# A change to a kernel

A Trainium2 kernel in Tile. Each change is traced through the code before it is run; then its result is given, and at the end why.

## The inputs

From the reference program:

~~~python
D_MODEL = 1024
BATCH = 1
SEQ = 256
DEPTH = 2
D_POOL = D_MODEL // 2
POOL_WINDOWS = (2, 4, 8, 16)
N_POOL_GROUPS = len(POOL_WINDOWS)
POOL_GROUP = D_POOL // N_POOL_GROUPS
D_ATTN = D_MODEL // 2
HEAD_DIM = 64
N_HEADS = D_ATTN // HEAD_DIM
DILATED_PATTERNS = ((128, 1), (512, 4), (2048, 16))
Q_BLOCK = 128
D_IN = D_POOL + 3 * D_ATTN
D_FF = 2816
N_EXPERTS = 8
TOP_K = 2
D_FF_EXPERT = 3584
EPS = 1e-6
N_DENSE = (DEPTH + 1) // 2
N_MOE = DEPTH // 2
D_MIX = D_MODEL
N_HEADS_A = 4
N_HEADS_B = 4
N_HEADS_C = D_MIX // HEAD_DIM - N_HEADS_A - N_HEADS_B
ROPE_DIM = HEAD_DIM // 4
ROPE_THETA = 500000.0
MOBA_BLOCK = 256
MOBA_TOPK = 3
DSA_TOPK = 256
IDX_HEADS = 8
IDX_DIM = 64
N_MOD = 9
RMS_EPS = 1e-6
NEG = -1e30
D_IN_2 = sum(SPLIT_SIZES)
_drawn_inputs = setup_inputs
def setup_inputs(seed=0):
    out = dict(first_inputs(seed))
    for name, value in second_inputs(seed + 1).items():
        if name != "x":
            out[name + "_2"] = value
    return out
def setup_inputs(seed=0):
    import zlib
    import numpy as np
    out = dict(_drawn_inputs(seed))
    spreads = {}
    factors = {'b_ada_2': 2.671, 'norm_g_2': 2.771, 'qk_g_2': 8.0, 'out_g_2': 4.263}
    for name, (base, spread) in spreads.items():
        noise = np.random.default_rng([zlib.crc32(name.encode()), seed]).standard_normal(out[name].shape)
        drawn = base * np.exp(spread * noise) if base else spread * noise
        out[name] = __import__('jax').numpy.asarray(drawn.astype(out[name].dtype))
    for name, factor in factors.items():
        out[name] = (out[name] * factor).astype(out[name].dtype)
    return out
~~~

## The kernel

This version passes the check below. Parts that the changes do not touch are left out, as marked.

~~~python
import math
from contextlib import ExitStack
import numpy as np
import concourse.bass as bass
import concourse.bacc as _bacc
import concourse.mybir as mybir
from concourse.tile import TileContext
F32 = mybir.dt.float32
F32R = mybir.dt.float32r
I32 = mybir.dt.int32
AF = mybir.ActivationFunctionType
ALU = mybir.AluOpType
AX = mybir.AxisListType
P = 128
D = 1024
S = 256
KC = D // P
DH = 64
EPS = 1e-6
FF1 = 2816
FFE = 3584
NE = 8
NEG = -float(2.0 ** 100)
MARK = -3.0e38
STOP = None
SKIP = False
# ... lines 27 to 29 left out
FINE_R, FINE_1, FINE_2 = 2, 1, 1
ORDER1 = (("dn", "dn"), ("acc", "trp"), "UcdAV0hgzB1y23ba", (0, 4))
ORDER = "IKOrrAV0fB13WC2SDT"
def _consts():
# ... lines 34 to 51 left out
    tri[:, 1] = np.where(r[None, :] <= r[:, None], 0.0, NEG)
    tri[:, 2] = np.where(r[:, None] >= r[None, :], -1.0, 0.0)
    tri[:, 3] = -1.0
    mk = np.zeros((P, 4, P), np.float32)
    mk[:, 0] = np.where(r[:, None] < r[None, :], NEG * 0.0, NEG)
    mk[:, 1] = 1.0
    mk[:, 2] = np.where(r[:, None] < r[None, :], 1.0, 0.0)
    mk[:, 3] = r[None, :]
    inv = (500000.0 ** (-np.arange(0, 16, 2, dtype=np.float32) / np.float32(16))).astype(np.float32)
    ang = t.astype(np.float32)[:, None] * inv[None, :]
    cos, sin = np.cos(ang).astype(np.float32), np.sin(ang).astype(np.float32)
    rope = np.stack([np.concatenate([cos, cos], 1), np.concatenate([-sin, sin], 1)], 1)
    rope = np.ascontiguousarray(rope.reshape(2, P, 2, 16).transpose(1, 0, 2, 3))
    pri = np.tile((NE - np.arange(NE, dtype=np.float32))[None, None, :], (P, 2, 1))
    return {"k_pool": pool, "k_lnc": lnc, "k_tri": tri, "k_mk": mk, "k_rope": rope, "k_pri": pri}
class K:
    def __init__(self, ctx, tc, a, out):
        self.tc, self.nc, self.a, self.out = tc, tc.nc, a, out
        nc = self.nc
        sb = ctx.enter_context(tc.tile_pool(name="sb", bufs=1))
        ps = ctx.enter_context(tc.tile_pool(name="ps", bufs=1, space=bass.MemoryType.PSUM))
        self.sb, self.ps = sb, ps
        self.dr = ctx.enter_context(tc.tile_pool(name="dr", bufs=1, space=bass.MemoryType.DRAM))
        self.n = 0
        self.bg = []
        self.debt = 0.0
        self.resid = None
        self.fine = 1
        self.half = sb.tile([P, 1], F32, name="half")
        nc.vector.memset(self.half, -0.5)
        self.x = [sb.tile([P, D], F32, name=f"x{t}") for t in range(2)]
        for hf in range(2):
            s = slice(hf * 512, hf * 512 + 512)
            nc.sync.dma_start(self.x[0][:, s], a["x"][0, 0:P, s])
        self.A = self.bc_row(a["norm_mix"][0])
        tri = sb.tile([P, 4, P], F32, name="tri")
        nc.sync.dma_start(tri, a["k_tri"])
        self.ident, self.causal, self.negtri, self.negones = tri[:, 0], tri[:, 1], tri[:, 2], tri[:, 3]
        nc.sync.dma_start(self.x[1], a["x"][0, P:2 * P, :])
        self.tri = tri
    def consts(self):
        nc, sb, a = self.nc, self.sb, self.a
        mk = self.tp([P, 2, P])
        nc.sync.dma_start(mk, a["k_mk"][:, 0:2])
        rr = sb.tile([P, 4, P], F32R, name="rr")
        nc.scalar.activation(rr[:, 0:2], self.tri[:, 0:2], AF.Copy)
        nc.scalar.activation(rr[:, 2:4], mk, AF.Copy)
        self.identr, self.causalr, self.strictr, self.onesr = rr[:, 0], rr[:, 1], rr[:, 2], rr[:, 3]
        self.rope = sb.tile([P, 2, 2, 16], F32, name="rope")
        nc.sync.dma_start(self.rope, a["k_rope"])
        cc = sb.tile([P, KC], F32, name="cc")
        nc.sync.dma_start(cc, a["c_2"].rearrange("o (p k) -> p (o k)", p=P))
        self.sc = sb.tile([P, KC], F32, name="sc")
        nc.scalar.activation(self.sc, cc, AF.Silu)
    def nm(self, s):
        self.n += 1
        return f"{s}_{self.n}"
    def t(self, tag, shape, dt=F32, bufs=1):
        return self.sb.tile(shape, dt, name=self.nm(tag), tag=tag, bufs=bufs)
    def ts(self, shape=(P, 512), dt=F32):
        return self.t("ts", list(shape), dt, TS)
    def tp(self, shape=(P, 512), dt=F32):
        return self.t("tp", list(shape), dt, TP)
    def lt(self, shape=(P, 512), dt=F32):
        return self.t("lt", list(shape), dt, LT)
    def t1(self, shape=(P, 256), dt=F32):
        return self.t("t1", list(shape), dt, T1)
    def h4(self, shape=(P, D), dt=F32):
        return self.t("h4", list(shape), dt, H4)
    def hT(self):
        return self.t("hT", [P, KC, P], F32R, HT)
    def qk(self, shape=(P, 4, S)):
        return self.t("qk", list(shape), F32, QK)
    def row(self):
        return self.t("row", [P, D], F32, ROW)
    def sm(self, n):
        return self.t("sm", [P, n], F32, 16)
    def acc(self):
        return self.ps.tile([P, 512], F32, name=self.nm("acc"), tag="acc", bufs=2)
    def tra(self):
        return self.ps.tile([P, 512], F32, name=self.nm("tra"), tag="tra", bufs=1)
    def trp(self):
        return self.ps.tile([P, 512], F32, name=self.nm("trp"), tag="trp", bufs=1)
    def dn(self):
        return self.ps.tile([P, 512], F32, name=self.nm("dn"), tag="dn", bufs=4)
    def bc_to(self, dst, ap):
        self.nc.sync.dma_start(dst, bass.AP(tensor=ap.tensor, offset=ap.offset, ap=[[0, P], [1, dst.shape[1]]]))
    def bc_row(self, ap):
        r = self.row()
        self.bc_to(r, ap)
        return r
    def run_bg(self, n=1):
        self.debt += n
        n = int(self.debt)
        self.debt -= n
        while n > 0 and self.bg:
            try:
                next(self.bg[0])
                n -= 1
            except StopIteration:
                self.bg.pop(0)
    def drain_bg(self):
        self.debt = 0.0
        self.run_bg(10 ** 9)
        self.debt = 0.0
    def raw(self, shape):
        return self.t("raw", list(shape), F32, RAW)
    def split(self, src, shape):
        nc = self.nc
        hi = self.t("whi", list(shape), F32R, WB)
        lo = self.t("wlo", list(shape), F32R, WB)
        nc.scalar.activation(hi, src, AF.Copy)
        if len(shape) == 2:
            w = D // self.fine
            for c in range(0, D, w):
                nc.vector.tensor_tensor(lo[:, c:c + w], src[:, c:c + w], hi[:, c:c + w], op=ALU.subtract)
        elif self.fine == 1:
            nc.vector.tensor_tensor(lo, src, hi, op=ALU.subtract)
        else:
            w = 2 * shape[2] // self.fine
            for j in range(2):
                for c in range(0, shape[2], w):
                    nc.vector.tensor_tensor(lo[:, j, c:c + w], src[:, j, c:c + w], hi[:, j, c:c + w], op=ALU.subtract)
        return hi, lo
    def load_cols(self, pieces, n):
        nc = self.nc
        res = []
        for h in range(4):
            r = self.raw([P, 2, n])
            o = 0
            for ap in pieces:
                m = ap.shape[1]
                nc.sync.dma_start(r[:, :, o:o + m], ap[h * 256:(h + 1) * 256, :].rearrange("(k p) n -> p k n", p=P))
                o += m
            hi, lo = self.split(r, [P, 2, n])
            res += [(hi[:, 0], lo[:, 0]), (hi[:, 1], lo[:, 1])]
        return res
    def load_rows(self, ap, n):
        res = []
        for c in range(n):
            r = self.raw([P, D])
            self.nc.sync.dma_start(r, ap[c * P:(c + 1) * P, :])
            res.append(self.split(r, [P, D]))
        return res
    def mm3(self, out, l, r, first, last):
        nc = self.nc
        nc.tensor.matmul(out, l[0], r[0], start=first, stop=False)
        nc.tensor.matmul(out, l[0], r[1], start=False, stop=False)
        nc.tensor.matmul(out, l[1], r[0], start=False, stop=last)
    def rstd(self, ss, n):
        nc = self.nc
        ms = self.sm(1)
        if n == 2:
            nc.vector.tensor_scalar(ms, ss[:, 0:1], ss[:, 1:2], EPS, op0=ALU.add, op1=ALU.add)
        else:
            nc.vector.tensor_scalar(ms, ss, EPS, None, op0=ALU.add)
        r = self.sm(1)
        nc.gpsimd.tensor_tensor(r, ms, self.half, op=ALU.pow)
        return r
    def row_rstd(self, src, n, junk):
        w = min(n, 512)
        k = n // w
        ss = self.sm(k)
        for c in range(k):
            s = slice(c * w, (c + 1) * w)
            self.nc.scalar.activation(junk[:, s], src[:, s], AF.Square, scale=1.0 / math.sqrt(n),
                                      accum_out=ss[:, c:c + 1])
        return self.rstd(ss, k)
    def flush(self, tb):
        if self.resid:
            for hf in range(2):
                self.resid(tb, hf)
            if tb:
                self.resid = None
    def norm(self, tb, A, sh=None):
        nc = self.nc
        self.flush(tb)
        h = self.h4()
        rs = self.row_rstd(self.x[tb], D, h)
        for c in range(2):
            s = slice(c * 512, c * 512 + 512)
            nc.vector.scalar_tensor_tensor(h[:, s], self.x[tb][:, s], rs, A[:, s], op0=ALU.mult, op1=ALU.mult)
            if sh is not None:
                nc.vector.tensor_tensor(h[:, s], h[:, s], sh[:, s], op=ALU.add)
        return h
    def transpose_split(self, h, hi, lo, c0, n, tags):
        nc = self.nc
        for j in range(0, n, 4):
            m = min(4, n - j)
            p = tags[(j // 4) % len(tags)]()
            for c in range(m):
                nc.tensor.transpose(p[:, c * P:(c + 1) * P], h[:, (j + c) * P:(j + c + 1) * P], self.ident)
            pv = p[:, :m * P].rearrange("p (c t) -> p c t", t=P)
            d = slice(c0 + j, c0 + j + m)
            nc.scalar.activation(hi[:, d, :], pv, AF.Copy)
            nc.vector.tensor_tensor(lo[:, d, :], pv, hi[:, d, :], op=ALU.subtract)
    def norm_T(self, A, sh=None):
        hT = []
        for tb in range(2):
            h = self.norm(tb, A, sh)
            hi, lo = self.hT(), self.hT()
            self.transpose_split(h, hi, lo, 0, KC, (self.trp, self.tra))
            hT.append((hi, lo))
        return hT
    def proj(self, hT, w, n, evac):
        for tb in range(len(hT)):
            p = self.acc()
            hi, lo = hT[tb]
            for k in range(KC):
                self.mm3(p[:, :n], (hi[:, k], lo[:, k]), w[k], k == 0, k == KC - 1)
            evac(tb, p[:, :n])
    def rows_acc(self, dn, aT, w, first, last):
        n = len(w)
        for tb in range(len(dn)):
            pairs = [(c, hf) for hf in range(2) for c in range(n)] if last else \
                    [(c, hf) for c in range(n) for hf in range(2)]
            for c, hf in pairs:
                s = slice(hf * 512, hf * 512 + 512)
                self.mm3(dn[tb][hf], (aT[tb][0][:, c], aT[tb][1][:, c]), (w[c][0][:, s], w[c][1][:, s]),
                         first and c == 0, last and c == n - 1)
    def add_x(self, tb, hf, p, g=None, f=1.0):
        nc = self.nc
        s = slice(hf * 512, hf * 512 + 512)
        x = self.x[tb][:, s]
        if g is None:
            nc.vector.tensor_tensor(x, p, x, op=ALU.add)
        else:
            t = self.tp()
            nc.vector.scalar_tensor_tensor(t, p, f, g[:, s], op0=ALU.mult, op1=ALU.mult)
            nc.vector.tensor_tensor(x, t, x, op=ALU.add)
    def gated(self, hT, wg, wu, o, n, tb_done, bg=0):
        nc = self.nc
        w = self.load_cols([wg[:, o:o + n]], n)
        sg = []
        def silu(tb, p):
            s = self.tp()
            nc.scalar.activation(s[:, :n], p, AF.Silu)
            sg.append(s)
        self.proj(hT, w, n, silu)
        self.run_bg(bg)
        w = self.load_cols([wu[:, o:o + n]], n)
        def mult(tb, p):
            nc.vector.tensor_tensor(sg[tb][:, :n], p, sg[tb][:, :n], op=ALU.mult)
            tb_done(tb, sg[tb])
        self.proj(hT, w, n, mult)
        self.run_bg(bg)
    def swiglu(self, hT, wg, wu, wd, ff, dn, ntb, bg=0, hook=None, pend=None):
        r = ff % 512
        groups = ([(0, r)] if r else []) + [(o, 512) for o in range(r, ff, 512)]
        def down(item, last):
            aT, o, n, first = item
            w = self.load_rows(wd[o:o + n, :], n // P)
            self.rows_acc(dn, aT, w, first, last)
        for gi, (o, n) in enumerate(groups):
            if gi == 0 and pend is not None:
                continue
            aT = []
            def split(tb, s):
                ah = self.ts([P, 4, P], F32R)
                al = self.ts([P, 4, P], F32R)
                self.transpose_split(s, ah, al, 0, n // P, ((self.trp, self.tra)[tb],))
                aT.append((ah, al))
            self.gated(hT, wg, wu, o, n, split, bg)
            if hook is not None:
                hook(gi)
# ... lines 317 to 320 left out
        down(pend, True)
    def dense_ffn(self, A, sh, wg, wu, wd, g=None, f=1.0, bg=0):
        hT = self.norm_T(A, sh)
        dn = [[self.dn() for _ in range(2)] for _ in range(2)]
        self.swiglu(hT, wg, wu, wd, FF1, dn, 2, bg)
        self.drain_bg()
        g = g() if g else None
        self.resid = lambda tb, hf: self.add_x(tb, hf, dn[tb][hf], g, f)
    def transposes_to(self, src, dst, tb, scale=None):
        nc = self.nc
        n = dst.shape[1]
        p = self.trp()
        for c in range(n):
            nc.tensor.transpose(p[:, c * P:(c + 1) * P], src[:, c * P:(c + 1) * P], self.ident)
        pv = p[:, :n * P].rearrange("p (c t) -> p c t", t=P)
        nc.scalar.activation(dst[:, :, tb * P:(tb + 1) * P], pv, AF.Copy)
    def softmax_pv(self, tb, qT, kT, v, v0, bias, o, stag, ptag):
# ... lines 338 to 341 left out
        pv = ptag()
        den = self.sm(nh)
        order = list(range(0, nh, 2)) + list(range(1, nh, 2))
        per = min(per, nh // 2)
        for h0 in range(0, nh, per):
            hs = per
            sp = stag()
            for i in range(hs):
# ... lines 350 to 354 left out
                bias(c)
            nm = self.sm(hs)
            nc.vector.tensor_reduce(nm, sp[:, :hs * kw].rearrange("p (h k) -> p h k", k=kw), axis=AX.X,
                                    op=ALU.max, negate=True)
            pr = self.ts()
            for i in range(hs):
                c = slice(i * kw, (i + 1) * kw)
                nc.scalar.activation(pr[:, c], sp[:, c], AF.Exp, bias=nm[:, i:i + 1],
                                     accum_out=den[:, order[h0 + i]:order[h0 + i] + 1])
            nb = hs * (tb + 1)
            tp = self.tra()
            for b in range(nb):
                nc.tensor.transpose(tp[:, b * P:(b + 1) * P], pr[:, b * P:(b + 1) * P], self.ident)
            pT = self.ts()
            nc.vector.tensor_copy(pT[:, :nb * P], tp[:, :nb * P])
            for i in range(hs):
                h = order[h0 + i]
                for kb in range(tb + 1):
                    b = i * (tb + 1) + kb
                    nc.tensor.matmul(pv[:, h * DH:(h + 1) * DH], pT[:, b * P:(b + 1) * P],
                                     v[kb][:, v0 + h * DH:v0 + (h + 1) * DH], start=kb == 0, stop=kb == tb)
        rd = self.sm(nh)
        nc.vector.reciprocal(rd, den)
        nc.vector.tensor_tensor(o.rearrange("p (h d) -> p h d", d=DH),
                                pv[:, :nh * DH].rearrange("p (h d) -> p h d", d=DH),
                                rd[:, :, None].to_broadcast([P, nh, DH]), op=ALU.mult)
    def ev_pairs(self, dst):
        nc = self.nc
        def f(tb, p):
            t = self.tp()
            nc.scalar.activation(t[:, 0:256], p[:, 0:256], AF.Copy, scale=0.125)
            nc.scalar.activation(t[:, 256:512], p[:, 256:512], AF.Copy)
            self.transposes_to(t, dst, tb)
        return f
    def mixer1(self, l, A):
# ... lines 390 to 394 left out
        def bias_table():
            if l == 0:
                self.consts()
            lnf = self.tp([P, 384])
            nc.sync.dma_start(lnf, a["k_lnc"])
            nc.scalar.activation(lnh, lnf, AF.Copy)
            nc.vector.tensor_tensor(lnl, lnf, lnh, op=ALU.subtract)
        hT = self.norm_T(A)
        v = [self.lt() for _ in range(2)]
        u = [self.lt() for _ in range(2)]
        o = [self.lt() for _ in range(2)]
        def bias(off, kw):
            def f(c):
                nc.tensor.matmul(c, self.identr, lnh[:, off:off + kw], start=False, stop=False, skip_group_check=True)
                nc.tensor.matmul(c, self.identr, lnl[:, off:off + kw], start=False, stop=True, skip_group_check=True)
            return f
        yT = [(self.hT(), self.hT()) for _ in range(2)]
        q, gains = {}, {}
        def p_qk(hb):
            q[hb] = self.qk()
            c = 512 + hb * 256
            w = self.load_cols([w_in[:, c:c + 256], w_in[:, c + 512:c + 768]], 512)
            self.proj(hT, w, 512, self.ev_pairs(q[hb]))
        def p_to(c, dst):
            w = self.load_cols([w_in[:, c:c + 512]], 512)
            self.proj(hT, w, 512, lambda tb, p: nc.scalar.activation(dst[tb], p, AF.Copy))
        def heads(hb, tb, stag, ptag):
            self.softmax_pv(tb, q[hb], q[hb][:, 2:4], v, hb * 256, bias(tb * P, P * (tb + 1)),
                            o[tb][:, hb * 256:(hb + 1) * 256], stag, ptag)
        def gain(name):
            gains[name] = self.lt()
            self.bc_to(gains[name], a[name][l])
# ... lines 427 to 439 left out
        def row_out(src, name, tb, c0):
            rs = self.row_rstd(src, 512, self.tp())
            nc.vector.scalar_tensor_tensor(src, src, rs, gains[name], op0=ALU.mult, op1=ALU.mult)
            self.transpose_split(src, yT[tb][0], yT[tb][1], c0, 4, (self.tra,))
        def pool_out(tb):
            p = self.trp()
            for g in range(4):
                nc.tensor.matmul(p[:, g * P:(g + 1) * P], q["d"][:, g, tb * P:(tb + 1) * P], q["w"][:, g], start=True,
                                 stop=True)
            z = self.tp()
            nc.vector.tensor_copy(z, p)
            row_out(z, "pool_scale", tb, 0)
# ... lines 452 to 459 left out
        dn = [[self.dn() for _ in range(2)] for _ in range(2)]
# ... lines 461 to 466 left out
    def moe(self, A):
# ... lines 468 to 473 left out
        ones, before, iota = mk[:, 1], mk[:, 2], mk[:, 3]
# ... lines 475 to 481 left out
        for tb in range(2):
            h = self.norm(tb, A)
            hs.append(h)
            hi, lo = self.hT(), self.hT()
            self.transpose_split(h, hi, lo, 0, KC, (self.trp, self.tra))
            hT.append((hi, lo))
            p = self.dn()
            for k in range(KC):
                self.mm3(p[:, :NE], (hi[:, k], lo[:, k]), (wrs[:, 0, k], wrs[:, 1, k]), k == 0, k == KC - 1)
            nc.vector.tensor_copy(lg[:, tb], p[:, :NE])
        for h in hs:
            hi, lo = [self.t("hT", [P, D], F32R, HT) for _ in range(2)]
# ... lines 494 to 496 left out
        def w16(name):
            return self.t(name, [P, 2, NE], F32, 1)
        def w2(name):
            return self.t(name, [P, 2, 1], F32, 1)
        def bc(t):
            return t.to_broadcast([P, 2, NE])
        def top(src, m, oh):
            v = w16("v")
            r = w2("r")
            nc.vector.tensor_reduce(m, src, axis=AX.X, op=ALU.max)
            nc.vector.tensor_tensor(v, src, bc(m), op=ALU.is_equal)
            nc.vector.tensor_tensor(v, v, pri, op=ALU.mult)
            nc.vector.tensor_reduce(r, v, axis=AX.X, op=ALU.max)
            nc.vector.tensor_tensor(oh, v, bc(r), op=ALU.is_equal)
        m1, m2 = w2("m1"), w2("m2")
        oh1, oh2, l2 = w16("oh1"), w16("oh2"), w16("l2")
        top(lg, m1, oh1)
        nc.vector.scalar_tensor_tensor(l2, oh1, MARK, lg, op0=ALU.mult, op1=ALU.add)
        top(l2, m2, oh2)
        e2, g1, g2 = w2("e2"), w2("g1"), w2("g2")
        nc.vector.tensor_tensor(e2, m2, m1, op=ALU.subtract)
        nc.scalar.activation(e2, e2, AF.Exp)
        nc.vector.tensor_scalar(g1, e2, 1.0, None, op0=ALU.add)
        nc.vector.reciprocal(g1, g1)
        nc.vector.tensor_tensor(g2, e2, g1, op=ALU.mult)
        gate, sel, tmp = w16("gate"), w16("sel"), w16("tmp")
        nc.vector.tensor_tensor(gate, oh1, bc(g1), op=ALU.mult)
        nc.vector.tensor_tensor(tmp, oh2, bc(g2), op=ALU.mult)
        nc.vector.tensor_tensor(gate, gate, tmp, op=ALU.add)
        nc.vector.tensor_tensor(sel, oh1, oh2, op=ALU.add)
        p = self.dn()
        nc.tensor.matmul(p[:, 0:NE], before, sel[:, 0], start=True, stop=True)
        nc.tensor.matmul(p[:, NE:2 * NE], before, sel[:, 1], start=True, stop=False)
        nc.tensor.matmul(p[:, NE:2 * NE], ones, sel[:, 0], start=False, stop=True)
        nc.tensor.matmul(p[:, 2 * NE:3 * NE], ones, sel[:, 0], start=True, stop=False)
        nc.tensor.matmul(p[:, 2 * NE:3 * NE], ones, sel[:, 1], start=False, stop=True)
        pos = w16("pos")
        nc.vector.scalar_tensor_tensor(pos, p[:, 0:2 * NE].rearrange("p (b e) -> p b e", e=NE), 1.0, sel,
                                       op0=ALU.add, op1=ALU.mult)
        nc.vector.tensor_scalar(pos, pos, -1.0, None, op0=ALU.add)
        cmax = self.t("cmax", [P, 1], F32, 1)
        nc.vector.tensor_reduce(cmax, p[:, 2 * NE:3 * NE], axis=AX.X, op=ALU.max)
        cnt = self.t("cnt", [P, 1], I32, 1)
        nc.vector.tensor_copy(cnt, cmax)
        def experts(blk):
            if blk:
                posb = self.t("posb", [P, 2, NE], F32, 1)
                nc.vector.tensor_scalar(posb, pos, -float(P * blk), None, op0=ALU.add)
            else:
                posb = pos
            def onehot(e):
                pe = self.t1([P, 2, P], F32R)
                for tb in range(2):
                    nc.vector.tensor_scalar(pe[:, tb], iota, posb[:, tb, e:e + 1], None, op0=ALU.is_equal)
                q = self.tra()
                for tb in range(2):
                    nc.tensor.transpose(q[:, tb * P:(tb + 1) * P], pe[:, tb].bitcast(F32), self.ident)
                pt = self.t1([P, 2, P], F32R)
                nc.scalar.activation(pt, q[:, :2 * P].rearrange("p (b t) -> p b t", t=P), AF.Copy)
                return pe, pt
            def gather(dst, src, pe, tag):
                for j in range(0, dst.shape[1], 4):
                    q = tag()
                    for c in range(4):
                        for tb in range(2):
                            nc.tensor.matmul(q[:, c * P:(c + 1) * P], src[tb][:, (j + c) * P:(j + c + 1) * P],
                                             pe[:, tb], start=tb == 0, stop=tb == 1)
                    nc.scalar.activation(dst[:, j:j + 4, :], q.rearrange("p (c t) -> p c t", t=P), AF.Copy)
            def tokens(pe, tag):
                g = []
                for i in range(2):
                    xg = self.hT()
                    gather(xg, [hr[0][i], hr[1][i]], pe, tag)
                    g.append(xg)
                return tuple(g)
            def prep(e):
                pe, pt = onehot(e)
                return tokens(pe, self.tra), pt
            first = None
            if blk:
                nxt = [prep(0)]
            else:
                pe, pt = onehot(0)
                parts = []
                def split(tb, s):
                    hi, lo = self.ts(dt=F32R), self.ts(dt=F32R)
                    nc.scalar.activation(hi, s, AF.Copy)
                    nc.vector.tensor_tensor(lo, s, hi, op=ALU.subtract)
                    parts.append((hi, lo))
                self.fine = FINE_R
                self.gated(hT, a["moe_wg"][0, 0], a["moe_wu"][0, 0], 0, 512, split)
                self.fine = 1
                nxt = [(tokens(pe, self.dn), pt)]
                aT = []
                for i in range(2):
                    d = self.ts([P, 4, P], F32R)
                    gather(d, [parts[0][i], parts[1][i]], pe, self.tra)
                    aT.append(d)
                first = ([tuple(aT)], 0, 512, True)
            for e in range(NE):
                xg, pt = nxt[0]
                def hook(gi):
                    if gi == 3 and e + 1 < NE:
                        nxt[0] = prep(e + 1)
                dn = [[self.dn() for _ in range(2)]]
                self.swiglu([xg], a["moe_wg"][0, e], a["moe_wu"][0, e], a["moe_wd"][0, e], FFE, dn, 1, hook=hook,
                            pend=None if e else first)
                for hf in range(2):
                    s = slice(hf * 512, hf * 512 + 512)
                    yh = self.ts(dt=F32R)
                    yl = self.ts(dt=F32R)
                    nc.scalar.activation(yh, dn[0][hf], AF.Copy)
                    nc.vector.tensor_tensor(yl, dn[0][hf], yh, op=ALU.subtract)
                    for tb in range(2):
                        q = self.tra()
                        nc.tensor.matmul(q, pt[:, tb], yh, start=True, stop=False)
                        nc.tensor.matmul(q, pt[:, tb], yl, start=False, stop=True)
                        x = self.x[tb][:, s]
                        nc.vector.scalar_tensor_tensor(x, q, gate[:, tb, e:e + 1], x, op0=ALU.mult, op1=ALU.add)
        experts(0)
        n = nc.values_load(cnt[0:1, 0:1], min_val=0, max_val=S)
        with tc.If(n > P):
            experts(1)
    def ada(self, l, i, seg, key, mode):
        nc, a = self.nc, self.a
        w = a["w_ada_2"][l].rearrange("(p k) n -> p k n", k=KC)[:, :, seg * D:(seg + 1) * D]
        acc = self.h4()
        for k in range(KC):
            r = self.raw([P, D])
            nc.sync.dma_start(r, w[:, k, :])
            if k == 0:
                nc.vector.tensor_scalar(acc, r, self.sc[:, 0:1], None, op0=ALU.mult)
            else:
                nc.vector.scalar_tensor_tensor(acc, r, self.sc[:, k:k + 1], acc, op0=ALU.mult, op1=ALU.add)
            if k < KC - 1:
                yield
        dst = self.rows[l, i, key] = self.dr.tile([1, D], F32, name=self.nm("mod"), tag=self.nm("mod"))
        row = acc[0:1, :]
        b = self.raw([1, D])
        g = self.raw([1, D]) if mode == "scale" else None
        nc.sync.dma_start(b, a["b_ada_2"][l:l + 1, seg * D:(seg + 1) * D])
        if mode == "scale":
            nc.sync.dma_start(g, a["norm_g_2"][l, i:i + 1])
        for hf in range(2):
            s = slice(hf * 512, hf * 512 + 512)
            hi = self.tp(dt=F32R)
            lo = self.tp(dt=F32R)
            nc.scalar.activation(hi, acc[:, s], AF.Copy)
            nc.vector.tensor_tensor(lo, acc[:, s], hi, op=ALU.subtract)
            p = self.tra()
            nc.tensor.matmul(p, self.onesr, hi, start=True, stop=False)
            nc.tensor.matmul(p, self.onesr, lo, start=False, stop=True)
            nc.vector.tensor_tensor(row[:, s], p[0:1, :], b[:, s], op=ALU.add)
            if mode == "scale":
                nc.vector.scalar_tensor_tensor(row[:, s], row[:, s], 1.0, g[:, s], op0=ALU.add, op1=ALU.mult)
        nc.sync.dma_start(dst, row)
        yield
    def mod_row(self, l, i, key):
        return self.bc_row(self.rows[l, i, key][0])
    def head_norm(self, src, nh, gain_ap, dst):
        nc = self.nc
        sq = self.tp() if nh > 4 else self.t1()
        nc.scalar.activation(sq[:, :nh * DH], src, AF.Square, scale=0.125)
        ms, rs, t = self.sm(nh), self.sm(nh), self.sm(nh)
        nc.vector.tensor_reduce(ms, sq[:, :nh * DH].rearrange("p (h d) -> p h d", d=DH), axis=AX.X, op=ALU.add)
        nc.vector.tensor_scalar(ms, ms, EPS, None, op0=ALU.add)
        with self.tc.issue_after(self.pre):
            nc.scalar.activation(t, ms, AF.Ln)
            nc.scalar.activation(rs, t, AF.Exp, scale=-0.5)
        nc.vector.tensor_tensor(t, rs, rs, op=ALU.mult)
        nc.vector.tensor_tensor(t, t, ms, op=ALU.mult)
        nc.vector.tensor_scalar(t, t, -0.5, 1.5, op0=ALU.mult, op1=ALU.add)
        nc.vector.tensor_tensor(rs, rs, t, op=ALU.mult)
        d3 = dst.rearrange("p (h d) -> p h d", d=DH)
        nc.vector.tensor_tensor(d3, src.rearrange("p (h d) -> p h d", d=DH),
                                rs[:, :, None].to_broadcast([P, nh, DH]), op=ALU.mult)
        gain_ap(dst)
    def do_rope(self, x3, nh, tb):
        nc = self.nc
        cs = self.rope[:, tb, 0][:, None, :].to_broadcast([P, nh, 16])
        sn = self.rope[:, tb, 1]
        u = self.t("rp", [P, 8, 16], F32, 2)[:, :nh]
        w = self.t("rp", [P, 8, 16], F32, 2)[:, :nh]
        nc.vector.tensor_tensor(w[:, :, 0:8], x3[:, :, 8:16], sn[:, None, 0:8].to_broadcast([P, nh, 8]), op=ALU.mult)
        nc.vector.tensor_tensor(w[:, :, 8:16], x3[:, :, 0:8], sn[:, None, 8:16].to_broadcast([P, nh, 8]), op=ALU.mult)
        nc.vector.tensor_tensor(u, x3[:, :, 0:16], cs, op=ALU.mult)
        nc.vector.tensor_tensor(x3[:, :, 0:16], u, w, op=ALU.add)
    def mixer2(self, l, A, sh, g2):
        nc, a = self.nc, self.a
        w_in = a["w_in_2"][l]
        self.fine = FINE_2
        qkg = self.t("qkg", [P, 4, DH], F32, 1)
        src = a["qk_g_2"][l]
        nc.sync.dma_start(qkg, bass.AP(tensor=src.tensor, offset=src.offset, ap=[[0, P], [DH, 4], [1, DH]]))
        nc.vector.tensor_scalar(qkg[:, 0:4:2], qkg[:, 0:4:2], 0.125, None, op0=ALU.mult)
        og = self.bc_row(a["out_g_2"][l])
        hT = self.norm_T(A, sh)
        oT = []
        self.pre = None
        def copy(t, p):
            act = nc.scalar.activation(t, p, AF.Copy)
            if self.pre is None:
                with self.tc.issue_after(act.ins):
                    self.pre = nc.scalar.preload_act_table_set("natural_log_exp_and_others").ins
        def finish(tb, c0, src):
            def gain(dst):
                nc.vector.tensor_tensor(dst, dst, og[:, c0 * P:(c0 + 2) * P], op=ALU.mult)
            on = self.t1([P, 256])
            self.head_norm(src, 4, gain, on)
            self.transpose_split(on, oT[tb][0], oT[tb][1], c0, 2, (self.tra,))
        kiT = self.lt([P, 1, S])
        vb = self.lt([P, 2, 256])
        vb = [vb[:, 0], vb[:, 1]]
        wi = [self.sm(8) for _ in range(2)]
        def ev_qi(tb, p):
            t = self.tp()
            copy(t, p)
            self.do_rope(t.rearrange("p (h d) -> p h d", d=DH), 8, tb)
            self.transposes_to(t, q["i"], tb)
        def ev_vb(tb, p):
            copy(vb[tb], p[:, 0:256])
            nc.vector.tensor_copy(wi[tb], p[:, 320:328])
            t = self.tp([P, P])
            nc.scalar.activation(t[:, 0:64], p[:, 256:320], AF.Copy)
            self.do_rope(t[:, 0:64].rearrange("p (h d) -> p h d", d=DH), 1, tb)
            nc.vector.tensor_copy(t[:, 64:128], t[:, 0:64])
            self.transposes_to(t, kiT, tb)
        br = [None, None]
        brs = self.lt([P, 2, S], F32R)
        def select(tb):
            kw = P * (tb + 1)
# ... lines 728 to 730 left out
            for h0 in range(0, 8, per):
                sp = self.dn()
                for i in range(per):
                    h = order[h0 + i]
# ... lines 735 to 739 left out
                for i in range(per):
                    h = order[h0 + i]
                    ri = r[:, i * kw:(i + 1) * kw]
                    if h == 0:
                        if tb:
                            nc.vector.tensor_scalar(sc[:, 0:P], ri[:, 0:P], wi[tb][:, 0:1], 0.0, op0=ALU.mult,
                                                    op1=ALU.add)
                        nc.vector.scalar_tensor_tensor(sc[:, kw - P:kw], ri[:, kw - P:kw], wi[tb][:, 0:1], self.causal,
                                                       op0=ALU.mult, op1=ALU.add)
                    else:
                        nc.vector.scalar_tensor_tensor(sc[:, :kw], ri, wi[tb][:, h:h + 1], sc[:, :kw], op0=ALU.mult,
                                                       op1=ALU.add)
                yield
            m8 = self.sm(8)
            for _ in range(8):
                nc.vector.max(m8, sc[:, :kw])
# ... lines 756 to 761 left out
        def both():
            yield from select(0)
            yield from select(1)
        sel = both()
        def run_sel(n):
            for _ in range(n):
                next(sel, None)
        def ev_qk(dst, gi):
            def f(tb, p):
                t = self.tp()
                t3 = t.rearrange("p (h d) -> p h d", d=DH)
                def gain(d):
                    d4 = d.rearrange("p (a h d) -> p a h d", a=2, d=DH)
                    for i in range(2):
                        nc.vector.tensor_tensor(d4[:, i], d4[:, i],
                                                qkg[:, gi + i][:, None, :].to_broadcast([P, 4, DH]), op=ALU.mult)
                copy(t, p)
                self.head_norm(t, 8, gain, t)
                self.do_rope(t3, 8, tb)
                self.transposes_to(t, dst, tb)
            return f
        def attend(tb, qk, v, bias, c0):
            o = self.t1([P, 256])
            self.softmax_pv(tb, qk, qk[:, 2:4], v, 0, bias, o, self.dn, self.dn)
            finish(tb, c0, o)
        def stick(hb, qk, ztag, ptag):
            pv = ptag()
            for h in range(4):
                lo = (h % 2) * DH
                qh, kh = qk[lo:lo + DH, h // 2], qk[lo:lo + DH, 2 + h // 2]
                z = ztag()
                kw = dict(skip_group_check=True)
# ... lines 794 to 799 left out
                with self.tc.issue_after(self.pre):
                    nc.scalar.activation(e, e, AF.Exp, scale=-1.0)
                    nc.scalar.activation(e, e, AF.Ln, bias=1.0)
                nc.vector.scalar_tensor_tensor(e, z[:, :384], 0.0, e, op0=ALU.max, op1=ALU.add)
                nc.tensor.matmul(z[:, 0:256], self.negtri, e[:, 0:256], start=False, stop=False, **kw)
                nc.tensor.matmul(z[:, 128:256], self.negones, e[:, 256:384], start=False, stop=False, **kw)
                nc.tensor.matmul(z[:, 256:384], self.negtri, e[:, 256:384], start=False, stop=True, **kw)
                am = self.ts([P, 384])
                nc.scalar.activation(am, z[:, :384], AF.Exp)
                hv = slice(hb * 256 + h * DH, hb * 256 + (h + 1) * DH)
                o0, o1 = pv[:, h * DH:(h + 1) * DH], pv[:, 256 + h * DH:256 + (h + 1) * DH]
                nc.tensor.matmul(o0, am[:, 0:128], vc[0][:, hv], start=True, stop=True)
# ... lines 812 to 816 left out
        def proj_c(hb):
            qk = self.qk()
            c = 2120 + hb * 256
            w = self.load_cols([w_in[:, c:c + 256], w_in[:, c + 512:c + 768]], 512)
            self.proj(hT, w, 512, self.ev_pairs(qk))
            return qk
        va = self.lt([P, 2, 256])
        va = [va[:, 0], va[:, 1]]
        vc = [self.lt() for _ in range(2)]
        q = {}
        def p_index():
            q["i"] = self.qk()
            w = self.load_cols([w_in[:, 1536:2048]], 512)
            self.proj(hT, w, 512, ev_qi)
        def p_key():
            w = self.load_cols([w_in[:, 1280:1536], w_in[:, 2048:2120]], 328)
            self.proj(hT, w, 328, ev_vb)
        def p_qk(key, gi):
            q[key] = self.qk()
            w = self.load_cols([w_in[:, 384 * gi:384 * gi + 512]], 512)
            self.proj(hT, w, 512, ev_qk(q[key], gi))
        def p_va():
            w = self.load_cols([w_in[:, 512:768]], 256)
            self.proj(hT, w, 256, lambda tb, p: copy(va[tb], p))
        def p_vc():
            w = self.load_cols([w_in[:, 3144:3656]], 512)
            self.proj(hT, w, 512, lambda tb, p: copy(vc[tb], p))
        def outs():
            for _ in range(2):
                oT.append((self.hT(), self.hT()))
        def att_a(tb):
            kw = P * (tb + 1)
            def bias(c):
                nc.tensor.matmul(c[:, kw - P:kw], self.identr, self.causalr, start=False, stop=True,
                                 skip_group_check=True)
            attend(tb, q["a"], va, bias, 0)
        def att_b(tb):
            kw = P * (tb + 1)
            def bias(c):
                nc.tensor.matmul(c, self.identr, br[tb][:, :kw], start=False, stop=True, skip_group_check=True)
            attend(tb, q["b"], vb, bias, 2)
        def p_c(hb):
            q[hb] = proj_c(hb)
        steps = {"A": lambda: p_qk("a", 0), "B": lambda: p_qk("b", 2), "I": p_index, "K": p_key, "V": p_va, "W": p_vc,
                 "O": outs, "0": lambda: att_a(0), "1": lambda: att_a(1), "2": lambda: att_b(0), "3": lambda: att_b(1),
                 "C": lambda: p_c(0), "D": lambda: p_c(1), "S": lambda: stick(0, q[0], self.dn, self.dn),
                 "T": lambda: stick(1, q[1], self.acc, self.trp), "f": lambda: run_sel(100), "s": lambda: run_sel(SEL),
                 "r": lambda: run_sel(2)}
        for c in ORDER:
            steps[c]()
        dn = [[self.dn() for _ in range(2)] for _ in range(2)]
        order = [(0, 4), (4, 4)]
        for i, (c, n) in enumerate(order):
            w = self.load_rows(a["w_out_2"][l][c * P:(c + n) * P, :], n)
            t = [(oT[tb][0][:, c:c + n], oT[tb][1][:, c:c + n]) for tb in range(2)]
            self.rows_acc(dn, t, w, i == 0, i == 1)
        self.fine = 1
        g2 = g2()
        self.resid = lambda tb, hf: self.add_x(tb, hf, dn[tb][hf], g2)
    def final(self):
        for tb in range(2):
            for hf in range(2):
                if self.resid:
                    self.resid(tb, hf)
                s = slice(hf * 512, hf * 512 + 512)
                self.nc.sync.dma_start(self.out[0, tb * P:(tb + 1) * P, s], self.x[tb][:, s])
    def rows_for(self, l, i, what):
        for w in what:
            seg, mode = {"A": (3 * i + 1, "scale"), "s": (3 * i, "shift"), "g": (3 * i + 2, "gate")}[w]
            self.bg.append(self.ada(l, i, seg, w, mode))
    def stop(self, s):
        return STOP is not None and STOP == s
    def main(self):
        nc, a = self.nc, self.a
        st = 0
        self.rows = {}
        self.rows_for(0, 0, "Asg")
        for l in range(0 if SKIP else 2):
            self.mixer1(l, self.bc_row(a["norm_mix"][l]) if l else self.A)
            if self.stop(st):
                return self.final()
            st += 1
            A = self.bc_row(a["norm_ffn"][l])
            if l == 0:
                self.dense_ffn(A, None, a["ffn_wg"][0], a["ffn_wu"][0], a["ffn_wd"][0], bg=BG0)
            else:
                self.moe(A)
            if self.stop(st):
                return self.final()
            st += 1
        if SKIP:
            st = 4
            self.consts()
        fn = self.bc_row(a["final_norm"])
        for tb in range(2):
            self.flush(tb)
            rs = self.row_rstd(self.x[tb], D, self.h4())
            nc.vector.scalar_tensor_tensor(self.x[tb], self.x[tb], rs, fn, op0=ALU.mult, op1=ALU.mult)
        if self.stop(st):
            return self.final()
        st += 1
        for l in range(2):
            for i in range(3):
                self.drain_bg()
                if i == 0:
                    self.rows_for(l, 1, "Asg")
                    self.rows_for(l, 2, "As")
                elif i == 2:
                    self.rows_for(l, 2, "g")
                    if l == 0:
                        self.rows_for(1, 0, "Asg")
                A, sh = self.mod_row(l, i, "A"), self.mod_row(l, i, "s")
                if i == 1:
                    self.mixer2(l, A, sh, lambda: self.mod_row(l, i, "g"))
                else:
                    j = i // 2
                    self.dense_ffn(A, sh, a["ffn_w1_2"][l, j], a["ffn_w3_2"][l, j], a["ffn_w2_2"][l, j],
                                   lambda: self.mod_row(l, i, "g"), 0.5, BG1)
                if self.stop(st):
                    self.drain_bg()
                    return self.final()
                st += 1
        self.final()
def kernel(**inputs):
    from concourse.bass_utils import run_bass_kernel_spmd
    nc = _bacc.Bacc("TRN2", target_bir_lowering=False, num_devices=1)
    arrays = {k: np.ascontiguousarray(np.asarray(v)) for k, v in inputs.items()}
    arrays.update(_consts())
    aps = {k: nc.dram_tensor(k, v.shape, mybir.dt.from_np(v.dtype), kind="ExternalInput").ap()
           for k, v in arrays.items()}
    out = nc.dram_tensor("out", (1, S, D), F32, kind="ExternalOutput").ap()
    with TileContext(nc) as tc:
        with ExitStack() as ctx:
            K(ctx, tc, aps, out).main()
    r = run_bass_kernel_spmd(nc, [arrays], core_ids=[0])
    return r.results[0]["out"]
~~~

## The check

Each version is built for the chip and then run in the instruction-level simulator with its race detector on. The run must end, and the outputs must be finite and agree with the reference within bounds. A version can fail by a data race, a semaphore race, a deadlock, NaN or inf, wrong values, a read of memory that it has not written, or a refusal by the build. The simulator fills memory that was never written with NaN and refuses most reads of bytes that still belong to an earlier tile. Tile gives a tile its slot at its first write; tiles of one tag take their slots in the order in which the code first writes them, while other ready work may be reordered; a deadlock over slots is found when the kernel is built.

## Change 1, to the kernel above

~~~diff
--- before.py
+++ after.py
@@ -76,6 +76,8 @@
         self.bg = []
         self.debt = 0.0
         self.resid = None
+        self.source = None
+        self.w0 = None
         self.fine = 1
         self.half = sb.tile([P, 1], F32, name="half")
         nc.vector.memset(self.half, -0.5)
@@ -173,16 +175,18 @@
                 for c in range(0, shape[2], w):
                     nc.vector.tensor_tensor(lo[:, j, c:c + w], src[:, j, c:c + w], hi[:, j, c:c + w], op=ALU.subtract)
         return hi, lo
-    def load_cols(self, pieces, n):
-        nc = self.nc
+    def fetch_cols(self, pieces, n, h):
+        r = self.raw([P, 2, n])
+        o = 0
+        for ap in pieces:
+            m = ap.shape[1]
+            self.nc.sync.dma_start(r[:, :, o:o + m], ap[h * 256:(h + 1) * 256, :].rearrange("(k p) n -> p k n", p=P))
+            o += m
+        return r
+    def load_cols(self, pieces, n, ahead=None):
         res = []
         for h in range(4):
-            r = self.raw([P, 2, n])
-            o = 0
-            for ap in pieces:
-                m = ap.shape[1]
-                nc.sync.dma_start(r[:, :, o:o + m], ap[h * 256:(h + 1) * 256, :].rearrange("(k p) n -> p k n", p=P))
-                o += m
+            r = ahead[h] if ahead else self.fetch_cols(pieces, n, h)
             hi, lo = self.split(r, [P, 2, n])
             res += [(hi[:, 0], lo[:, 0]), (hi[:, 1], lo[:, 1])]
         return res
@@ -227,10 +231,13 @@
         nc = self.nc
         self.flush(tb)
         h = self.h4()
-        rs = self.row_rstd(self.x[tb], D, h)
+        if self.source:
+            x, rs = self.source(tb, h)
+        else:
+            x, rs = self.x[tb], self.row_rstd(self.x[tb], D, h)
         for c in range(2):
             s = slice(c * 512, c * 512 + 512)
-            nc.vector.scalar_tensor_tensor(h[:, s], self.x[tb][:, s], rs, A[:, s], op0=ALU.mult, op1=ALU.mult)
+            nc.vector.scalar_tensor_tensor(h[:, s], x[:, s], rs, A[:, s], op0=ALU.mult, op1=ALU.mult)
             if sh is not None:
                 nc.vector.tensor_tensor(h[:, s], h[:, s], sh[:, s], op=ALU.add)
         return h
@@ -281,7 +288,7 @@
             nc.vector.tensor_tensor(x, t, x, op=ALU.add)
     def gated(self, hT, wg, wu, o, n, tb_done, bg=0):
         nc = self.nc
-        w = self.load_cols([wg[:, o:o + n]], n)
+        w, self.w0 = self.load_cols([wg[:, o:o + n]], n, self.w0), None
         sg = []
         def silu(tb, p):
             s = self.tp()
@@ -608,12 +615,13 @@
                     nc.scalar.activation(yh, dn[0][hf], AF.Copy)
                     nc.vector.tensor_tensor(yl, dn[0][hf], yh, op=ALU.subtract)
                     for tb in range(2):
-                        q = self.tra()
+                        q = (self.tra if e < NE - 1 else self.dn)()
                         nc.tensor.matmul(q, pt[:, tb], yh, start=True, stop=False)
                         nc.tensor.matmul(q, pt[:, tb], yl, start=False, stop=True)
                         x = self.x[tb][:, s]
                         nc.vector.scalar_tensor_tensor(x, q, gate[:, tb, e:e + 1], x, op0=ALU.mult, op1=ALU.add)
         experts(0)
+        self.next_rows()
         n = nc.values_load(cnt[0:1, 0:1], min_val=0, max_val=S)
         with tc.If(n > P):
             experts(1)
@@ -873,6 +881,31 @@
         self.fine = 1
         g2 = g2()
         self.resid = lambda tb, hf: self.add_x(tb, hf, dn[tb][hf], g2)
+    def next_rows(self):
+        self.drain_bg()
+        self.fn = self.bc_row(self.a["final_norm"])
+        self.A = self.mod_row(0, 0, "A")
+        n = FF1 % 512
+        self.nw = [self.fetch_cols([self.a["ffn_w1_2"][0, 0][:, :n]], n, h) for h in range(4)]
+    def final_norm(self, tb, junk):
+        nc = self.nc
+        x, t = self.x[tb], self.qk([P, D])
+        ss = self.sm(2)
+        r1 = self.row_rstd(x, D, junk)
+        for c in range(2):
+            s = slice(c * 512, c * 512 + 512)
+            nc.vector.tensor_tensor(t[:, s], x[:, s], self.fn[:, s], op=ALU.mult)
+            nc.scalar.activation(junk[:, s], t[:, s], AF.Square, scale=1.0 / math.sqrt(D), accum_out=ss[:, c:c + 1])
+        q, r2 = self.sm(1), self.sm(1)
+        nc.vector.tensor_tensor(q, r1, r1, op=ALU.mult)
+        nc.vector.tensor_scalar(r2, ss[:, 0:1], ss[:, 1:2], q, op0=ALU.add, op1=ALU.mult)
+        nc.vector.tensor_scalar(r2, r2, EPS, None, op0=ALU.add)
+        nc.gpsimd.tensor_tensor(r2, r2, self.half, op=ALU.pow)
+        nc.vector.tensor_tensor(r2, r2, r1, op=ALU.mult)
+        nc.vector.tensor_scalar(x, t, r1, None, op0=ALU.mult)
+        if tb:
+            self.source = None
+        return t, r2
     def final(self):
         for tb in range(2):
             for hf in range(2):
@@ -907,13 +940,9 @@
         if SKIP:
             st = 4
             self.consts()
-        fn = self.bc_row(a["final_norm"])
-        for tb in range(2):
-            self.flush(tb)
-            rs = self.row_rstd(self.x[tb], D, self.h4())
-            nc.vector.scalar_tensor_tensor(self.x[tb], self.x[tb], rs, fn, op0=ALU.mult, op1=ALU.mult)
-        if self.stop(st):
-            return self.final()
+        if SKIP:
+            self.next_rows()
+        self.source, self.w0 = self.final_norm, self.nw
         st += 1
         for l in range(2):
             for i in range(3):
@@ -925,7 +954,8 @@
                     self.rows_for(l, 2, "g")
                     if l == 0:
                         self.rows_for(1, 0, "Asg")
-                A, sh = self.mod_row(l, i, "A"), self.mod_row(l, i, "s")
+                A = self.A if (l, i) == (0, 0) else self.mod_row(l, i, "A")
+                sh = self.mod_row(l, i, "s")
                 if i == 1:
                     self.mixer2(l, A, sh, lambda: self.mod_row(l, i, "g"))
                 else:
~~~

### Trace

1. The hunks, in order.
- `__init__`: adds `self.source`, `self.w0`, both None. No memory.
- `load_cols`: the DMA part becomes `fetch_cols` (tag "raw", `[P, 2, n]`, RAW slots); `ahead` supplies four raw tiles fetched earlier.
- `norm`: `x, rs` may come from `self.source(tb, h)`; `h` (tag "h4") serves as junk.
- `gated`: passes `self.w0` to the wg load, then clears it.
- `experts`: for e = 7 the scatter tile `q` moves from PSUM tag "tra" (1 slot) to "dn" (4 slots).
- `moe`: `self.next_rows()` is called between `experts(0)` and `tc.If(n > P)`.
- `next_rows`: drains `bg`, two "row" tiles (`fn`, `A`), four "raw" tiles `[P, 2, 256]`.
- `final_norm`: one "qk" tile `[P, D]`, five "sm" tiles, writes `x`.
- `main`: the final norm loop goes; `source` and `w0` are set; for (0, 0) `A` is `self.A`.

2. Does the prefetch match its reader? `FF1 % 512` = 2816 − 2560 = 256. In `swiglu`, `groups` begins with `(0, r)` = (0, 256), so the first `gated` wants `wg[:, 0:256]` with n = 256. For l = 0, i = 0, `wg` is `a["ffn_w1_2"][0, 0]`, the tensor `next_rows` fetches. Rows h·256 to h·256+256 for h = 0..3 agree with the old loop. `w0` is set in `main` after `moe` has been traced, so the `gated` calls inside `experts(1)` see None. Shapes and contents match.

3. Is `final_norm` the same arithmetic? Old: x' = x·r1·fn, then r2 = (mean(x'²)+EPS)^−0.5 and h = x'·r2·A. New: t = x·fn; `ss` holds two halves of mean(t²); `(ss0 + ss1)·q` with q = r1² gives mean(x'²); pow −0.5; times r1. Then h = t·(r2·r1)·A, equal to the old h. The residual `x = t·r1` is x'. Both pointer scalars in the `tensor_scalar` are fp32. The gpsimd pow reads SBUF only. `source` clears at tb = 1, so the next norm takes the ordinary path. `t` is 4 KiB per partition, the size of `(P, 4, S)` fp32, so the "qk" tag does not grow. `resid` was cleared in the `moe` norm and `norm` still calls `flush`. The values are right.

4. Does `self.rows[0, 0, "A"]` exist and is it written? `rows_for(0, 0, "Asg")` queues the generators at the start; `dense_ffn` and `next_rows` both call `drain_bg`. `ada` ends with `nc.sync.dma_start(dst, row)` before `mod_row` reads it, through a DRAM pool tile that Tile tracks. Closed by `self.drain_bg()` at the head of `next_rows`.

5. Can "dn" carry the scatter at e = 7? Slots: 4. Live: `dn[0][0]`, `dn[0][1]`. Earlier dn tiles (e = 6 pair, router `p`) have all their readers traced before.
- hf = 0, tb = 0: q takes the third slot; tb = 1: the fourth.
- hf = 1, tb = 0: needs a release. `dn[0][0]` is last read by `yh`, `yl` of hf = 0, which do not depend on this q. Free.
- hf = 1, tb = 1: `dn[0][1]` is released after `yh`, `yl` of hf = 1, which are this q's inputs anyway; the first q is also free.
Each q is a whole bank with its own `start=True`, so no group shares written-bits with another. No cycle here, in either block.

6. Do the "row" tiles survive the conditional? `fn` and `A` are written before the `If` and read after it. `experts(1)` calls neither `row` nor `bc_row`, so it asks for no row slot. After the block, `fn`, `A`, `sh` are live together: `sh` is read in `norm(0)` after `fn` is read, and `fn` is read again in `final_norm(1)`. In the passing code `mixer2` holds `A`, `sh` and `og` together: `og` is written before `norm_T(A, sh)` in tag order only after `A`, `sh`, so it could wait for their release, and ROW ≥ 3 is not proved by that. The value of ROW is left out. With ROW = 2, `sh` would wait for `fn`'s release at tb = 1, whose `h` needs only H4 ≥ 2; `fn`'s readers do not depend on `sh`, so that can resolve. Not a certain fault.

7. Do the "raw" tiles survive the conditional? Writes: four `dma_start` in `fetch_cols`, traced before the `If`. Reads: `self.split(r, ...)` in the first `gated` of the second-part `dense_ffn`, traced after the `If`. A tile is released only after all its accessors, so four raw slots are held from before the block until after it. An `If` block is scheduled as one unit, with nothing from outside interleaved, so those splits cannot run during it.

Inside the block, `experts(1)` runs `swiglu`, whose `gated` calls `load_cols` with `ahead` None, hence `self.raw([P, 2, 512])`, and `load_rows` takes `self.raw([P, D])`. Tiles of one tag are first written in code order, so these come after the four `nw` tiles. By value of RAW:
- RAW < 4: the last `nw` tile waits for the release of the first, whose reader lies beyond the `If`; every raw tile in the block is behind it in tag order. A cycle.
- RAW = 4: all slots are held; the first `raw` of e = 0, h = 0 in the block waits for a split that is scheduled after the block. A cycle.
- RAW ≥ 5: RAW − 4 slots remain. Each raw tile in the block is read only by its own `split` (one activation, one subtract) and then released, so even one free slot lets h = 0, 1, 2, 3 go through in turn. No cycle.
The cycle is one of slots, found at build, whether or not n > 128 at run time.

8. Which value is RAW? The constant stands in lines 27 to 29, left out. The printed lines do not give its value. Each slot is 4 KiB per partition. The SBUF total cannot be formed, since TS, HT, WB and the rest are also unseen. The diff changes no constant, so whatever depth served streaming loads must now also hold four tiles across the block.

9. After the block, `main` drains nothing new and queues `ada` generators; these take raw tiles only in `run_bg`, after the first `load_cols` has consumed `nw`. The removed loop carried no wait other than Tile's dependences on `x`, which `final_norm` keeps by reading `x` after the scatter adds. On VectorE the write `x = t·r1` follows the reads of `x` and is tracked.

10. Weighing. Arithmetic, indices, PSUM use and DRAM rows close. The open point is step 7: four raw tiles written before a discrete conditional that itself allocates raw, read only after it. It is a build-time deadlock for RAW ≤ 4 and harmless for RAW ≥ 5. No printed line reserves a fifth slot, so nothing shown closes the suspicion. The forecast is a deadlock over "raw" slots found at build, with a real chance of passing if RAW exceeds 4.

Verdict before the run: it deadlocks (chance of passing: 45 in 100).

### Result

The version deadlocked.

~~~text
DeadlockException: Deadlock detected!
Tile qkg_7421_29435 (needed by I-29436, InstDMACopy from kernel.py::698) is waiting for a slot of tag 'qkg' of pool 'sb' (bufs=1); all of that tag's slots are held by qkg_6254_24368.
Tile row_5852_22623 (needed by I-22624, InstDMACopy from kernel.py::140) is waiting for a slot of tag 'row' of pool 'sb' (bufs=3); all of that tag's slots are held by row_3341_13138, row_3342_13140, row_784_3428.
Tile raw_3359_13219 (needed by I-13164, BassTileConditionalBlock from kernel.py::626) is waiting for a slot of tag 'raw' of pool 'sb' (bufs=8); only 4 of that tag's slots are held (by raw_3343_13142, raw_3344_13144, raw_3345_13146, raw_3346_13148), but this control-flow block can't start until as many are free as its body uses.
If the tiles on a line above must be live at the same time, raise bufs= for their tag or give some of them another tag.
  line 978, in kernel: with TileContext(nc) as tc:
~~~

## Trying a fix

Step 7 found the conflict: `raw_3343` to `raw_3346` are the `nw` tiles held across the `If`. With bufs=8, the block must reserve its body's raw slots before starting; the remaining four fall short, contrary to the RAW ≥ 5 case. The prefetch needs a tag `experts(1)` never allocates: `lt`.

~~~diff
--- before.py
+++ after.py
@@ -176,6 +176,6 @@
                     nc.vector.tensor_tensor(lo[:, j, c:c + w], src[:, j, c:c + w], hi[:, j, c:c + w], op=ALU.subtract)
         return hi, lo
-    def fetch_cols(self, pieces, n, h):
-        r = self.raw([P, 2, n])
+    def fetch_cols(self, pieces, n, h, tile=None):
+        r = (tile or self.raw)([P, 2, n])
         o = 0
         for ap in pieces:
@@ -887,5 +887,5 @@
         self.A = self.mod_row(0, 0, "A")
         n = FF1 % 512
-        self.nw = [self.fetch_cols([self.a["ffn_w1_2"][0, 0][:, :n]], n, h) for h in range(4)]
+        self.nw = [self.fetch_cols([self.a["ffn_w1_2"][0, 0][:, :n]], n, h, self.lt) for h in range(4)]
     def final_norm(self, tb, junk):
         nc = self.nc
~~~

The block no longer finds raw slots held by tiles read after it. Each prefetched [P, 2, 256] fp32 tile takes 2 KiB, exactly the default `lt` size, so the tag does not grow. The mixers likely give `lt` enough slots for four tiles, even if a left-out router constant also sits there. The `row` and `qkg` waiters lie behind the block and should clear. The unseen LT value is the main risk. Chance of passing: 85 in 100.

The patched version passed the check.

The pass confirms that moving the four prefetched tiles to `lt` cures the fault; the patched version was not run on a chip. The whole prefetch stays before the block, and no order is added beyond four `lt` slots held across it. That `experts(1)` "never allocates" `lt`, and that `lt` has enough slots, were guesses in part, since `swiglu` has left-out lines and LT is unseen.

## Why change 1 failed

The message gives the rule for the raw tag here: this control-flow block can't start until as many raw slots are free as its body uses. The body is taken as a whole, so it does not help that `load_cols` and `load_rows` in `experts(1)` release each raw tile after its own `split`. A tile written before the block and read only after it keeps its slot for that whole time.

Before the change, the second part's first `gated` fetched its raw tiles inside `load_cols`, after the block. The raw tiles written before the block also had their readers before it. All raw slots could therefore come free at the `If`.

The lines for 'row' and 'qkg' name later tiles, stalled behind the block. They were no second fault, since the patched version passed with those lines unchanged.

On a chip. The build stops while the instructions are being ordered, so no program exists and nothing reaches a chip.

The trace in hindsight. Step 7 decided it: four raw tiles are written before the `If` and read after it. Its condition was wrong, so the cause was reached only in part. False in step 7, for RAW ≥ 5: "even one free slot lets h = 0, 1, 2, 3 go through in turn" and "No cycle"; RAW is 8, four slots did remain, and the block still could not start. False in step 10: "harmless for RAW ≥ 5". Step 8 left RAW open. Step 10 forecast the deadlock rightly, but its chance of passing rested on the same false condition. Step 1 also miscounted: `final_norm` takes six "sm" tiles, three of its own and three through `row_rstd`, not five; this had no bearing on the result. Step 6's doubt is settled: ROW is 3, and the patched version keeps those row lines, as it keeps the "dn" scatter of step 5.

To carry over. When a change prefetches tiles before a `tc.If` and reads them after it, check whether the block's body allocates from the same tag. A few spare slots may not suffice, since, as the message here puts it for the raw tag, the block can't start until as many are free as its body uses.
